# A change to a kernel

A Trainium2 kernel in raw Bass. Each change is traced through the code before it is run; then its result is given, and at the end why.

## The inputs

From the reference program:

~~~python
D_MODEL = 1024
BATCH = 1
SEQ = 512
DEPTH = 1
N_META = 16
D_MIX = D_MODEL
GLA_HEADS = 4
GLA_DK = D_MIX // 4 // GLA_HEADS
GLA_DV = D_MIX // 2 // GLA_HEADS
GLA_RANK = 16
GLA_TAU = 16.0
GLA_CHUNK = 64
GLA_PAD = GLA_CHUNK - N_META
SWA_HEADS = 8
SWA_KV_HEADS = 2
SWA_GROUP = SWA_HEADS // SWA_KV_HEADS
SWA_HD = D_MIX // 2 // SWA_HEADS
SWA_WINDOW = 128
SWA_BLOCK = 128
ROPE_DIM = SWA_HD // 4
ROPE_THETA = 500000.0
D_FF = 4 * D_MODEL
EPS = 1e-5
IN_SIZES = (GLA_HEADS * GLA_DK,
            GLA_HEADS * GLA_DK,
            GLA_HEADS * GLA_DV,
            GLA_HEADS * GLA_DV,
            GLA_RANK,
            SWA_HEADS * SWA_HD,
            SWA_KV_HEADS * SWA_HD,
            SWA_KV_HEADS * SWA_HD)
D_IN = sum(IN_SIZES)
CHUNK = 64
Q_BLOCK = 128
EPS_2 = 1e-6
DA_HEADS = 8
DA_HEAD_DIM = 64
DA_WIDTH = DA_HEADS * 2 * DA_HEAD_DIM
ROPE_THETA_2 = 10000.0
ML_HEADS = 4
ML_WIDTH = D_MODEL
ML_HEAD_DIM = ML_WIDTH // ML_HEADS
CONV_WIDTH = 4
D_FF_2 = 2816
def setup_inputs(seed=0):
    out = dict(first_inputs(seed))
    for name, value in second_inputs(seed + 1).items():
        if name != "x":
            out[name + "_2"] = value
    return out
def setup_inputs(seed=0):
    import zlib
    import numpy as np
    out = dict(_drawn_inputs(seed))
    spreads = {}
    factors = {'norm_mix_w': 2.874,
     'gla_norm_w': 5.855,
     'sinks': 64.0,
     'norm_ff_w': 3.049,
     'lambda_q1_2': 23.524,
     'lambda_k1_2': 64.0,
     'lambda_q2_2': 4.304,
     'lambda_k2_2': 2.802,
     'g_subln_2': 4.623,
     'conv_b_2': 8.0,
     'ml_skip_2': 8.0,
     'g_mlnorm_2': 7.05,
     'g_ff2_2': 3.032}
    for name, (base, spread) in spreads.items():
        noise = np.random.default_rng([zlib.crc32(name.encode()), seed]).standard_normal(out[name].shape)
        drawn = base * np.exp(spread * noise) if base else spread * noise
        out[name] = __import__('jax').numpy.asarray(drawn.astype(out[name].dtype))
    for name, factor in factors.items():
        out[name] = (out[name] * factor).astype(out[name].dtype)
    return out
~~~

## The kernel

This version passes the check below. Parts that the changes do not touch are left out, as marked.

~~~python
from contextlib import ExitStack
import numpy as np
import concourse.bass as bass
from concourse import mybir
F32 = mybir.dt.float32
F32R = mybir.dt.float32r
I32 = mybir.dt.int32
ALU = mybir.AluOpType
ACT = mybir.ActivationFunctionType
AX = mybir.AxisListType
P = 128
T = 512
META = 16
D = 1024
KT = D // P
# ... lines 16 to 24 left out
AH, AHD = 8, 64
# ... lines 26 to 40 left out
IN2 = ([("q", P * j) for j in range(8)] + [("k", D + P * j) for j in range(7)] + [("v", 2 * D + P * j) for j in range(8)]
# ... lines 42 to 57 left out
C_SIDE = C_IN2 + len(IN2)
C_QKV = C_SIDE + len(SIDE)
# ... lines 60 to 83 left out
    after = np.zeros((P, P), np.float32)
# ... lines 85 to 110 left out
def build(nc, t, out):
    ctx = ExitStack()
    with ctx:
# ... lines 114 to 117 left out
        bank = [ctx.enter_context(nc.psum_tensor(f"bank{b}", [P, T], F32)) for b in range(8)]
# ... lines 119 to 166 left out
        chunk_hi, chunk_lo, chunk_done = sem("chunk_hi"), sem("chunk_lo"), sem("chunk_done")
# ... lines 168 to 172 left out
        def s(name):
            if name not in S:
                S[name] = sem(name)
            return S[name]
# ... lines 177 to 185 left out
        def source(c):
# ... lines 187 to 197 left out
            if C_IN2 <= c < C_QKV:
                return [(cols(t["w_in_2"][0], (IN2 + SIDE)[c - C_IN2][1]), (0, P))]
# ... lines 200 to 257 left out
        tabs = sb("tabs", [P, 2, META + T])
# ... lines 259 to 264 left out
        on = [tl(41), tl(42), tl(22), tl(23)]
# ... lines 266 to 311 left out
        A, B, E = tiles(0, 8), tiles(8, 8), tiles(32, 8)
# ... lines 313 to 315 left out
        rot2 = [tiles(24, 4), tiles(28, 4), tiles(24, 4), tiles(34, 4)]
        tabs2 = tabs
# ... lines 318 to 323 left out
        xm_t = [tabs[:, k, 0:T] for k in range(2)]
        outst = [xm_t[side_index(n) % 2] if name == "xm" else tl(40 + n % 2) for n, (name, _) in enumerate(SIDE)]
        after = sb("after", [P, P])
        g32 = tl(42)
        f4, b4 = tabs[0:MH, 0, 0:T], tabs[0:MH, 1, 0:T]
# ... lines 329 to 340 left out
        obuf = [tabs[:, :, 0:T], gg[:, :, 0:T]]
# ... lines 342 to 425 left out
        def _(act):
            link = Link(act, s("act_link"))
            A_ = nc.scalar.activation
            def hi(c, static=None):
                static = c if static is None else static
                if isinstance(c, int):
                    if c >= CHUNKS:
                        return
                    if c >= SPLITS:
                        act.wait_ge(chunk_done, c - SPLITS + 1)
                else:
                    i, per, base = c
                    act.wait_ge(chunk_done, i * per + (base - SPLITS + 1))
# ... lines 439 to 441 left out
            def split_hi(n, kt, src, shift=0.0):
                if n > 0 and kt == (2 if n in BESIDE else 0):
                    act.wait_ge(chunk_done, split_last[n - 1] + 1)
# ... lines 445 to 505 left out
            def place(n):
# ... lines 507 to 509 left out
                for k0 in range(0, P, 2 * w):
                    for par_ in range(2):
                        for cp in range(2):
                            src = bank[4 + 2 * par_ + cp][:, :].rearrange("p (c h i) -> p c h i", c=2, h=2)
                            ins = A_(AT[k0:k0 + w, 2 * cp:2 * cp + 2, par_::2, k0 + w:k0 + 2 * w],
                                     src[k0:k0 + w, :, :, k0 + w:k0 + 2 * w], ACT.Copy)
# ... lines 516 to 566 left out
            def sw_exp(b, heads=range(SH)):
# ... lines 568 to 571 left out
                k0 = P if b == 0 else 0
                for u in heads:
                    link(A_(SW[m][:, u, k0:272], SW[m][:, u, k0:272], ACT.Exp, bias=nm[m][:, u:u + 1], accum_out=rs[m][:, u:u + 1]))
                if SH - 1 in heads:
                    A_(rs[m], rs[m], ACT.Copy).then_inc(s("sw_exp"), 1)
            for c, (name, c0) in enumerate(IN1):
# ... lines 578 to 603 left out
                act.wait_ge(chunk_done, c + 1)
# ... lines 605 to 675 left out
            def ffn1_group(g, chunk, last=False):
                hi(*chunk(0))
                for j in range(2):
                    act.wait_ge(chunk_done, 4 * g + (C_FF1 + j + 1))
# ... lines 680 to 686 left out
            def ffn2_group(g, base, hid0, chunk, before_first=None, in_second=None, last=False):
# ... lines 688 to 690 left out
                for j in range(2):
                    act.wait_ge(chunk_done, 6 * g + (base + 2 * j + 1))
# ... lines 693 to 729 left out
            for i, name in enumerate(("c_cos2", "c_sin2")):
                act.dma_start(tabs[:, i, 0:T], t[name]).then_inc(s("const2"), 16)
            act.dma_start(chunked, t["c_chunked"]).then_inc(s("const2"), 16)
            act.dma_start(after[:, :], t["c_after"]).then_inc(s("const2"), 16)
            def rot_dma(bt):
                src = (A, B)[bt // 2][:, 4 * (bt % 2):4 * (bt % 2) + 4, :]
                act.wait_ge(s("in2_out"), 4 * bt + 4)
                if bt == 2:
                    act.wait_ge(s("rot2_done"), 1)
                for r in (0, 64):
                    for a, b in ((0, 32), (32, 0)):
                        act.dma_start(rot2[bt][r + a:r + a + 32, :, :], src[r + b:r + b + 32, :, :])\
                            .then_inc(s(f"rot2_in{bt % 2}"), 16)
            for n, (name, c0) in enumerate(IN2):
                c, j = C_IN2 + n, c0 // P % 8
                hi(c + AHEAD)
                if n in (4, 8, 12):
                    rot_dma(n // 4 - 1)
                if name in PAIRED and c % 2 == 0:
                    continue
                act.wait_ge(chunk_done, c + 1)
                b = bank[n % 4][:, :]
                if name == "q":
                    ins = A_(A[:, j, :], b, ACT.Copy, scale=AHD ** -0.5)
                elif name == "k":
                    ins = A_(B[:, j, :], b, ACT.Copy)
                else:
                    for x in range(2):
                        ins = A_(C[:, 2 * x:2 * x + 2, (j - 1) * P:(j + 1) * P],
                                 bank[(n - 1 + x) % 4][:, :].rearrange("p (b v) -> p b v", b=2), ACT.Copy)
                        if x == 0:
                            ins.then_inc(s("in2_out"), 1)
                ins.then_inc(s("in2_out"), 1)
            def store_side(n, b):
                if n >= 2:
                    act.wait_ge(s(f"spilled{n % 2}"), 16 * (n // 2))
# ... lines 766 to 773 stand in the diff
            def group_squares(g):
                act.wait_ge(s("av_done"), 4 * (g + 1))
                for q in range(4):
                    ins = A_(oa[g % 2][:, q * P:(q + 1) * P], bank[5][:, q * P:(q + 1) * P], ACT.Square, accum_out=ass_[:, q:q + 1])
                ins.then_inc(s("ass_ready"), 1)
            def group_out(g):
                b, hh = divmod(g, 2)
                act.wait_ge(s("oat_done"), g + 1)
                A_(A[:, 4 * hh:4 * hh + 4, b * P:(b + 1) * P], bank[7][:, :].rearrange("p (h q) -> p h q", h=4), ACT.Copy,
                   scale=sc[:, 63:64]).then_inc(s("ya_out"), 1)
            def mixed_out(i):
                b = i // AH
                act.wait_ge(s("at_t"), i + 1)
                if i >= 2:
                    act.wait_ge(s("av_done"), i - 1)
                A_(amT[i % 2][:, 0:b + 1, :], bank[4][:, 0:(b + 1) * P].rearrange("p (b q) -> p b q", q=P), ACT.Copy).then_inc(s("amt_out"), 1)
            def conv_silu(kt):
                act.wait_ge(s("conv"), kt + 1)
                A_(E[:, kt, :], E[:, kt, :], ACT.Silu).then_inc(s("xc_ready"), 1)
            UNITS = NB * AH
            SILU_AT = {20: range(4), 30: range(4, KT)}
            for i in range(UNITS + 1):
                if i < UNITS:
                    b, h = divmod(i, AH)
                    N = (b + 1) * P
                    act.wait_ge(s("at_nm"), i + 1)
                    for c in range(2):
                        p = 2 * (i % 2) + c
                        ins = A_(ex[i % 2][c][:, 0:N], ex[i % 2][c][:, 0:N], ACT.Exp, bias=anm[:, p:p + 1], accum_out=asum[:, p:p + 1])
                    ins.then_inc(s("at_exp"), 1)
                    hi(C_SIDE + i + AHEAD)
# ... lines 805 to 817 left out
                if i < UNITS:
                    act.wait_ge(chunk_done, C_SIDE + i + 1)
# ... lines 820 to 826 left out
            for m in range(3):
# ... lines 828 to 831 left out
                for pair in range(2):
                    c = C_QKV + 2 * m + pair
                    hi(c + AHEAD)
                    for q in range(4):
                        if q < 3:
                            act.wait_ge(s("qkv_done"), 3 * (c - C_QKV) + q + 1)
                        else:
                            act.wait_ge(chunk_done, c + 1)
                        if c == C_QKV and q == 1:
                            act.wait_ge(s("av_done"), UNITS)
                        A_((Ct, B, Dt)[m][:, 4 * pair + q, :], bank[q][:, :], ACT.Copy).then_inc(s("qkv_out"), 1)
# ... lines 843 to 856 left out
            for i in range(8):
# ... lines 858 to 860 left out
                if second:
                    A_(Dv[b].rearrange("p (i v) -> p i v", i=2)[:, :, MHD:MHD + 1], ones[:, 0:2].unsqueeze(2), ACT.Copy)
                A_(heads, bank[i % 4][:, :].rearrange("p (h v) -> p h v", h=2), ACT.Copy).then_inc(s("vt_out"), 1)
            def pa_evac(n):
                hi(C_PA + n + AHEAD)
                act.wait_ge(chunk_done, C_PA + n + 1)
# ... lines 867 to 910 left out
            for n in range(KT):
                A_(B[:, n, :], B[:, n, :], ACT.Sigmoid)
# ... lines 913 to 941 left out
        def _(pe):
# ... lines 943 to 958 left out
            def project(c, out, static=None, filling=None, between=None):
                static = c if static is None else static
                wait_split(c)
                for kt in range(KT):
                    if filling is not None:
                        wait_high(filling, kt)
                        by_high(out, *w(static, kt), xhi[:, kt, :], kt == 0)
                        wait_low(filling, kt)
                        ins = mm(out, w(static, kt)[0], xlo[:, kt, :], start=False, stop=(kt == KT - 1))
                        continue
                    if between is not None:
                        between(kt)
                    ins = three(out, *w(static, kt), xhi[:, kt, :], xlo[:, kt, :], kt == 0, kt == KT - 1)
                return ins
            def project_two(c, outs, filling, lag, between=None):
                wait_split(c)
                for kt in range(KT + lag):
# ... lines 976 to 982 left out
                    elif kt >= lag:
                        k2 = kt - lag
                        ins = three(outs[1], *w(c + 1, k2), xhi[:, k2, :], xlo[:, k2, :], k2 == 0, k2 == KT - 1)
                        if k2 == KT - 1:
                            ins.then_inc(chunk_done, 1)
                    if kt < KT:
                        wait_low(filling, kt)
                        for n in range(2 if lag == 0 else 1):
                            ins = mm(outs[n], w(c + n, kt)[0], xlo[:, kt, :], start=False, stop=(kt == KT - 1))
                            if kt == KT - 1:
                                ins.then_inc(chunk_done, 1)
                    if between is not None:
                        between(kt)
# ... lines 996 to 1017 left out
            def idle_products(n, b=3):
                for _ in range(n):
                    mm(bank[b][:, 0:2 * P], ones[:, :], ones[:, :].unsqueeze(1).to_broadcast([P, 2, P]), start=True, stop=True)
# ... lines 1021 to 1163 left out
            def sw_score(b, n):
# ... lines 1165 to 1167 left out
                k0, at = P if b == 0 else 0, META + (b - 1) * (META + P)
                mm(out[:, k0:272], q, keys_w[r0:r0 + 64, at + k0:at + 272], start=True, stop=True).then_inc(s("sw_s"), 1)
# ... lines 1170 to 1176 left out
            def sw_turn(b, n):
# ... lines 1178 to 1187 left out
                else:
                    k0 = (0, P + META)[kb]
                    for x in range(4):
                        ins = nc.tensor.transpose(out[:, x * P:(x + 1) * P], SW[b % 2][:, 4 * g + x, k0:k0 + P], ident[:, :])
# ... lines 1192 to 1202 left out
            for c, (name, c0) in enumerate(IN1):
# ... lines 1204 to 1213 left out
                else:
                    pairs = {16: lambda kt: sw_pair(0, kt - 1) if kt % 2 else None,
                             18: lambda kt: first_turn(kt // 2) if kt % 2 and kt // 2 < len(turns(0)) else None}.get(c)
                    ins = project(c, out, between=pairs) if c else project_turning(c, out)
# ... lines 1218 to 1220 left out
                if c not in DONE_LATER:
                    ins.then_inc(chunk_done, 2 if paired or c - 1 in DONE_LATER else 1)
# ... lines 1223 to 1270 left out
            def out1_half(n, part):
# ... lines 1272 to 1281 left out
                if kt == KT - 1:
                    ins.then_inc(chunk_done, 1)
# ... lines 1284 to 1295 left out
            for n in range(4, KT):
                project(C_OUT1 + n, out1_bank(n)[:, :]).then_inc(chunk_done, 1)
            def ffn_group(g, base, per, hb, hid0, first, filling=None, static=None, before_down=None, before_third=None, before_fourth=None):
# ... lines 1299 to 1302 left out
                for j in range(2 if first else 0, n1):
# ... lines 1304 to 1309 left out
                    project(c0 + j, bank[j][:, :], static=st + j).then_inc(chunk_done, 1)
                def down(j, x):
                    ins = three(bank[(4 + x) % 8][:, :], *w(st + n1 + j, x), hidhi[:, j, :], hidlo[:, j, :], j == 0, j == 1)
                    if x == KT - 1:
                        ins.then_inc(chunk_done, 1)
# ... lines 1315 to 1375 left out
            spread(3)
            own_parts()
            ffn_group(0, C_FFA, 6, H_base["FFA"], HID0["FFA"], True, 3, C_FFA,
                      before_down=free_banks, before_third=own_total, before_fourth=lambda: spread(2))
            with pe.Fori(0, (G_FF2 - 1) // 2) as i:
                for m in range(2):
                    ffn_group(i * 2 + (1 + m), C_FFA, 6, H_base["FFA"], HID0["FFA"], False, None, C_FFA + 6 + 6 * m)
            pe.wait_ge(H_added, H_base["OUT2"] - 4)
            ada(24, 40)
            norm(4, [])
            ada_turn(2)
            idle_products(1)
            spread(4)
            ada(40, 72)
            for n, (name, _) in enumerate(IN2):
                c, out = C_IN2 + n, bank[n % 4][:, :]
                if name in PAIRED and c % 2:
                    continue
                if n == 0:
                    project_two(c, [bank[0][:, :], bank[1][:, :]], 4, 0, lambda kt: ada_turn(3) if kt == 5 else None)
                if n < 2:
                    continue
                if n >= 4:
                    pe.wait_ge(s("in2_out"), n - 3 + (name in PAIRED))
                if name in PAIRED:
                    project_pair(c, [bank[n % 4], bank[(n + 1) % 4]]).then_inc(chunk_done, 2)
                else:
                    project(c, out).then_inc(chunk_done, 1)
            UNITS = NB * AH
            def scores(i):
# ... lines 1406 to 1413 stand in the diff
                       start=True, stop=True).then_inc(s("at_s"), 1)
            def turn(i):
                pe.wait_ge(s("am_ready"), i + 1)
                if i:
                    pe.wait_ge(s("amt_out"), i)
                for kb in range(i // AH + 1):
                    ins = nc.tensor.transpose(bank[4][:, kb * P:(kb + 1) * P], am[i % 2][:, kb * P:(kb + 1) * P], ident[:, :])
                ins.then_inc(s("at_t"), 1)
            def av(i):
                b, h = divmod(i, AH)
                pe.wait_ge(s("amt_out"), i + 1)
                if h % 4 == 0 and i:
                    pe.wait_ge(s("oa_out"), i // 4)
                for kb in range(b + 1):
                    ins = mm(bank[5][:, (h % 4) * P:(h % 4 + 1) * P], amT[i % 2][:, kb, :], C[:, kb, h * P:(h + 1) * P],
                             start=(kb == 0), stop=(kb == b))
                ins.then_inc(s("av_done"), 1)
            def group_turn(g):
                pe.wait_ge(s("oa_out"), g + 1)
                if g:
                    pe.wait_ge(s("ya_out"), g)
# ... lines 1435 to 1450 stand in the diff
                else:
                    turn(i - 1)
                g, ph = divmod(i - 5, 4)
                if ph == 0 and 0 <= g < 7:
                    group_turn(g)
                if 1 <= i < UNITS:
                    av(i - 1)
            def gate_logits(m):
                for i in range(8):
                    rows = 32 * (i % 4)
                    ins = mm(bank[7][rows:rows + 8, :], wif[:, 8 * m + i, :], (Ct, B, Dt)[m][:, i, :],
                             start=(m == 0 and i < 4), stop=(m == 2 and i >= 4), skip_group_check=True)
                return ins
            for k in range(6):
                m, pair = divmod(k, 2)
                c = C_QKV + k
                wait_split(c)
                for q in range(4):
                    head, e = 2 * pair + q // 2, q % 2
                    if k:
                        pe.wait_ge(s("qkv_out"), 4 * k + q - 3)
                    for kt in range(2):
                        if k % 4 == 0 or m == 0 or m == 2:
                            pe.wait_ge(x_ready, 8 * (5 if m < 2 else 6) + 2 * head + kt + 1)
                        col = (2 * (q // 2) + kt) * MHD + e * P
                        n = 5 if m < 2 else 6
                        ins = three(bank[q][:, :], whi[:, c % SPLITS, col:col + P], wlo[:, c % SPLITS, col:col + P],
                                    split_high(n, 2 * head + kt), split_low(n, 2 * head + kt), kt == 0, kt == 1)
                    ins.then_inc(chunk_done if q == 3 else s("qkv_done"), 1)
                    if k == 0 and q == 1:
# ... lines 1481 to 1490 left out
            def pa_chunk(n):
                project(C_PA + n, bank[pa_bank[n]][:, :], filling=7 if n == 0 else None).then_inc(chunk_done, 1)
# ... lines 1493 to 1513 left out
            def pb_part(n, part):
# ... lines 1515 to 1523 left out
                if kt == KT - 1:
                    ins.then_inc(chunk_done, 1)
            def head_scores(h):
                for J in range(NB):
# ... lines 1528 to 1537 left out
                    for e in range(2):
                        ins = mm(bank[2 + i % 2][:, 0:N], B[:, 2 * h + e, J * P:(J + 1) * P], Ct[:, 2 * h + e, J * P:T],
# ... lines 1540 to 1575 left out
            for n in range(3, KT):
                if n >= 4:
                    pe.wait_ge(s("merged"), n - 3)
                project(C_PB + n, bank[n % 4][:, :]).then_inc(chunk_done, 1)
            for n in range(KT):
# ... lines 1581 to 1583 left out
                project(C_OUT2 + n, bank[n % 4][:, :], filling=9 if n == 0 else None).then_inc(chunk_done, 1)
# ... lines 1585 to 1616 left out
        def _(dve):
# ... lines 1618 to 1630 left out
            def split_lo(n, kt, src, shift=None):
# ... lines 1632 to 1634 left out
                else:
                    ins = V.scalar_tensor_tensor(out=xlo[:, kt, :], in0=src, scalar=shift, in1=xhi[:, kt, :].bitcast(F32),
                                                 op0=ALU.add, op1=ALU.subtract)
                ins.then_inc(x_ready, 1)
            def rstd_diag(k):
                dve.wait_ge(s("std_ready"), STD_NO[k])
                link(V.reciprocal(rstd4, std4))
                for half in range(2):
                    V.tensor_tensor(diag[:, 2 * half * P:2 * (half + 1) * P].rearrange("p (b q) -> p b q", b=2),
                                    ident[:, :].unsqueeze(1).to_broadcast([P, 2, P]),
                                    rstd4[:, 2 * half:2 * half + 2].unsqueeze(2).to_broadcast([P, 2, P]),
# ... lines 1646 to 1694 left out
            V.tensor_tensor(um[:, :, 0:META], bank[3][:, 0:P].rearrange("p (k t) -> p k t", k=KT),
                            g.unsqueeze(2).to_broadcast([P, KT, META]), ALU.mult).then_inc(s("um_ready"), 1)
# ... lines 1697 to 1709 left out
            link(V.tensor_tensor(msel[:, :], ident[:, 0:META], ident[:, 32:32 + META], ALU.add))
            link(V.tensor_tensor(msel[:, :], msel[:, :], ident[:, 64:64 + META], ALU.add))
            link(V.tensor_tensor(msel[:, :], msel[:, :], ident[:, 96:96 + META], ALU.add))
# ... lines 1713 to 1722 left out
            for j in range(2):
                v = tl(25)[:, 128 * j:128 * j + 128]
                link(V.tensor_tensor_reduce(junk, v[:, 0:64], v[:, 64:128], 1.0, 0.0, ALU.mult, ALU.add, lam[:, j:j + 1]))
            V.tensor_copy(junk[:, 0:1], sc[:, 1:2]).then_inc(s("lam_sums"), 1)
            dve.wait_ge(s("act_once"), ONCE["lam_exp"])
            link(V.tensor_scalar(lam[:, 4:5], lam[:, 2:3], lam[:, 3:4], LAMBDA_INIT, ALU.subtract, ALU.add))
# ... lines 1729 to 1734 left out
            def rotate(x, r, cos, sin):
                link(V.tensor_tensor(x, x, cos, ALU.mult))
                link(V.tensor_tensor(r, r, sin, ALU.mult))
                return V.tensor_tensor(x, x, r, ALU.add)
# ... lines 1739 to 1742 left out
            def diff(lv):
# ... lines 1744 to 1748 left out
                r = first[:, :, :, n - 1:n].to_broadcast([P, 2, T // (2 * n), n])
# ... lines 1750 to 1759 left out
            def head_mask():
                dve.wait_ge(s("ident_loaded"), 32)
                link(V.tensor_reduce(own_head[:, 0:8], ident[:, :].rearrange("p (u k) -> p u k", u=8), AX.X, ALU.add))
                V.tensor_copy(msel8[:, :].rearrange("p (u k) -> p u k", u=SH), msel[:, :].unsqueeze(1).to_broadcast([P, SH, META]))
                link(V.tensor_tensor(own_head[:, 8:12], own_head[:, 0:4], own_head[:, 4:8], ALU.add))
            def gate_sums():
                dve.wait_ge(s("act_once"), ONCE["softplus"])
                for j in range(2):
                    V.tensor_scalar(gg[:, j, META:], bank[5 + j][:, :], pc("b_gate", j), 0.0, ALU.add, ALU.min)
                    link(V.tensor_scalar(gg[:, j, 0:META], bank[7][:, j * META:(j + 1) * META], pc("b_gate", j), 0.0, ALU.add, ALU.min))
                link(V.tensor_tensor(T1, gg[:, :, META:], T1, ALU.subtract))
                link(V.tensor_tensor(e1m, gg[:, :, 0:META], e1m, ALU.subtract))
                for j in range(2):
                    for b in range(NB):
                        V.tensor_tensor_scan(gg[:, j, META + b * P:META + (b + 1) * P], ones[:, :], T1[:, j, b * P:(b + 1) * P],
                                             0.0, ALU.mult, ALU.add)
                    link(V.tensor_tensor_scan(gg[:, j, 0:META], ones[:, 0:META], e1m[:, j, :], 0.0, ALU.mult, ALU.add))
                V.tensor_copy(sc[:, 57:58], sc[:, 1:2]).then_inc(s("g_ready"), 1)
            def select(n):
# ... lines 1779 to 1781 left out
                m = levels[:, n, :].unsqueeze(1).unsqueeze(1).to_broadcast([P, 2, 2, P])
# ... lines 1783 to 1787 left out
            def key_diffs():
                dve.wait_ge(s("ql_ready"), len(LEVELS) - 1)
                last = bx.rearrange("p j (c t) -> p j c t", c=NB)
                V.tensor_tensor(DE[1].rearrange("p j (c t) -> p j c t", c=NB),
                                last[:, :, :, P - 1:P].to_broadcast([P, 2, NB, P]), last, ALU.subtract)
                V.tensor_tensor(e1m, gg[:, :, META - 1:META].to_broadcast([P, 2, META]), gg[:, :, 0:META],
# ... lines 1794 to 1801 left out
            def rope():
                dve.wait_ge(s("rot_in"), 8 * 16)
                link(rotate(skm, skmrot, tabs[:, 0, 0:META], tabs[:, 1, 0:META]))
                rotate(sqk, rot, *(tabs[:, i, META:].unsqueeze(1).to_broadcast([P, 5, T]) for i in range(2)))\
                    .then_inc(s("rope_done"), 1)
            def window_keys():
                dve.wait_ge(s("rope_done"), 1)
                V.tensor_copy(kw[:, :, 0:META], skm.unsqueeze(1).to_broadcast([P, NB, META]))
                V.tensor_copy(kw[:, :, META:], sqk[:, 4, :].rearrange("p (b t) -> p b t", b=NB)).then_inc(s("rope_done"), 1)
            def states():
                dve.wait_ge(s("st_done"), 1)
                for n in range(NB):
                    for j in range(2):
                        for hh in range(2):
# ... lines 1816 to 1820 left out
                            else:
                                ins = V.scalar_tensor_tensor(out=dst, in0=state[r, n - 1, j, c0:c0 + P], scalar=decay[r, j, n - 1:n],
                                                             in1=src, op0=ALU.mult, op1=ALU.add)
                    link(ins)
                V.tensor_copy(sc[:, 59:60], sc[:, 1:2]).then_inc(s("st_ready"), 1)
            def sw_mask(b):
                k0, m = P if b == 0 else 0, b % 2
                if b >= 2:
                    dve.wait_ge(s("sw_pt"), turned[b - 1])
                for n, h in enumerate(HEADS):
                    dve.wait_ge(s("sw_s"), b * SH + n + 1)
                    V.tensor_tensor_reduce(SW[m][:, h, k0:272], score_bank(b, n)[:, k0:272], window[:, k0:], 1.0,
                                           sinks[:, h:h + 1], ALU.add, ALU.max, mx[m][:, h:h + 1]).then_inc(s("sw_sd"), 1)
                dve.wait_ge(s("sw_sd"), SH * (b + 1))
                link(V.tensor_scalar(nm[m], mx[m], -1.0, None, ALU.mult))
                V.tensor_tensor(es[m], sinks[:, :], nm[m], ALU.add).then_inc(s("sw_nm"), 1)
            def sw_normalise(b):
                dve.wait_ge(s("sw_exp"), b + 1)
                rd = rden[b % 2]
                link(V.tensor_tensor(rd, rs[b % 2], es[b % 2], ALU.add))
                link(V.reciprocal(rd, rd))
                V.tensor_tensor(SWM[b % 2].rearrange("p (u k) -> p u k", u=SH), SW[b % 2][:, :, P:P + META],
                                rd.unsqueeze(2).to_broadcast([P, SH, META]), ALU.mult)
                p = SW[b % 2].rearrange("p u (c w) -> p u c w", c=2)[:, :, 1 if b == 0 else 0:, 0:P]
                rd = rd.unsqueeze(2).unsqueeze(3).to_broadcast([P, SH, 1 if b == 0 else 2, P])
# ... lines 1846 to 1898 left out
            def sw_copy(b, n):
                g, kb = turns(b)[n]
                dve.wait_ge(s("sw_pt"), turned[b] + n + 1)
                if kb == 2:
                    ins = V.tensor_tensor(PT[kb].rearrange("p (x q) -> p x q", x=4),
                                          weight_bank(b, n)[:, 0:P].unsqueeze(1).to_broadcast([P, 4, P]),
                                          own_head[:, 8:12].unsqueeze(2).to_broadcast([P, 4, P]), ALU.mult)
# ... lines 1906 to 1908 left out
            def normalise(c):
                V.tensor_tensor(on[c].rearrange("p (h v) -> p h v", h=GH), bank[4 + c][:, :].rearrange("p (h v) -> p h v", h=GH),
                                rsg[:, c * GH:(c + 1) * GH].unsqueeze(2).to_broadcast([P, GH, P]), ALU.mult).then_inc(s("on_ready"), 1)
            dve.wait_ge(s("oss"), 1)
            V.tensor_scalar(ssg, ssg, 1.0 / GDV, EPS1, ALU.mult, ALU.add).then_inc(s("ovar"), 1)
# ... lines 1914 to 1936 left out
            def sum_square(k, kt):
# ... lines 1938 to 1941 left out
                V.tensor_tensor(sq_sum, sq_sum, sq_tile(kt), ALU.add).then_inc(s("sq_summed"), 1)
            for kt in range(4, KT):
                split_lo(1, kt, mixo[kt])
            for c in range(C_OUT1, C_FF1):
# ... lines 1946 to 1952 left out
                dve.wait_ge(chunk_done, c + 1)
                V.tensor_tensor(H[:, n, :], H[:, n, :], out1_bank(n)[:, :], ALU.add).then_inc(H_added, 1)
            def add_quad(g, base, per, quad, gate, then_norm=None):
                for x in range(4 * quad, 4 * quad + 4):
# ... lines 1957 to 1960 left out
                    else:
                        dve.wait_ge(chunk_done, g * per + (base + per))
                    V.scalar_tensor_tensor(out=H[:, x, :], in0=bank[(4 + x) % 8][:, :], scalar=gate(x), in1=H[:, x, :],
                                           op0=ALU.mult, op1=ALU.add).then_inc(H_added, 1)
# ... lines 1965 to 1969 left out
            def ffn_group(g, base, per, gate, chunk, then_norm=None, before_hidden=None, before_adds=None):
# ... lines 1971 to 1974 left out
                for j in range(2):
# ... lines 1976 to 1979 left out
                    else:
                        dve.wait_ge(chunk_done, g * per + (base + 2 * j + 2))
# ... lines 1982 to 2005 left out
            def modulation(n, q0, q1, names):
# ... lines 2007 to 2009 left out
                link(V.tensor_tensor(mods[:, q0:q1].rearrange("p (r g) -> p r g", g=4), turned_,
                                     par[:, a + q0:a + q1].rearrange("p (r g) -> p r g", g=4), ALU.add))
                for n, name in names:
                    m = 3 * n + 1
                    link(V.scalar_tensor_tensor(out=gscale[:, 8 * n:8 * n + 8], in0=mods[:, 8 * m:8 * m + 8], scalar=one_col,
                                                in1=par[:, pcol[name]:pcol[name] + 8], op0=ALU.add, op1=ALU.mult))
# ... lines 2016 to 2020 left out
            def gains():
                modulation(1, 0, 24, [(0, "g_ff1_2")])
                link(V.tensor_tensor(gain23, gscale[:, 0:8], par[:, pcol["final_norm_w"]:pcol["final_norm_w"] + 8], ALU.mult))
                V.tensor_copy(sc[:, 61:62], sc[:, 1:2]).then_inc(s("mods_out"), 1)
            def own_scale():
                dve.wait_ge(s("own_out"), 2)
                for kt in range(KT):
                    ins = V.scalar_tensor_tensor(out=H[:, kt, :], in0=H[:, kt, :], scalar=pc("final_norm_w", kt), in1=own_rstd,
                                                 op0=ALU.mult, op1=ALU.mult)
                link(ins)
                V.tensor_copy(sc[:, 61:62], sc[:, 1:2]).then_inc(s("mods_out"), 1)
            take_sums(1)
            norm(3, before_use=gains)
            lo(C_FFA - 1 + AHEAD)
            ffn_group(0, C_FFA, 6, lambda x: gate_half[:, x:x + 1], lambda j: (C_FFA + j + AHEAD,),
                      before_hidden=lambda: rstd_diag(2), before_adds=own_scale)
            with dve.Fori(0, (G_FF2 - 1) // 2 - 1) as i:
                for m in range(2):
                    b0 = C_FFA + 6 + 6 * m + AHEAD
                    ffn_group(i * 2 + (1 + m), C_FFA, 6, lambda x: gate_half[:, x:x + 1], lambda j: ((i, 12, b0 + j), b0 + j))
            for g in range(G_FF2 - 2, G_FF2):
                ffn_group(g, C_FFA, 6, lambda x: gate_half[:, x:x + 1], lambda j: ffn_chunk(C_FFA + 6 * g + j + AHEAD),
                          4 if g == G_FF2 - 1 else None)
            take_sums(3)
            norm(4, before_use=lambda: modulation(2, 24, 40, [(1, "g_mix_2")]), in_loop=lambda: take_sums(4))
            lo(C_IN2 - 1 + AHEAD)
            modulation(3, 40, 72, [(2, "g_ff2_2")])
            V.tensor_copy(sc[:, 61:62], sc[:, 1:2]).then_inc(s("mods_out"), 1)
            link(V.tensor_scalar(sc[:, 63:64], pc("g_subln_2"), 1.0 - LAMBDA_INIT, None, ALU.mult))
            def rotate2(bt):
                x = (A, B)[bt // 2][:, 4 * (bt % 2):4 * (bt % 2) + 4, :]
# ... lines 2052 to 2063 stand in the diff
                V.tensor_tensor(oa[g % 2].rearrange("p (h v) -> p h v", h=4), bank[5][:, :].rearrange("p (h v) -> p h v", h=4),
                                ars[:, 0:4].unsqueeze(2).to_broadcast([P, 4, P]), ALU.mult).then_inc(s("oa_out"), 1)
            def conv(n, d):
# ... lines 2067 to 2074 stand in the diff
                    ins = V.scalar_tensor_tensor(out=E[:, n, d:], in0=x[:, 0:T - d], scalar=w, in1=E[:, n, d:],
                                                 op0=ALU.mult, op1=ALU.add)
                    if d < CONV - 1:
                        link(ins)
                    else:
                        ins.then_inc(s("conv"), 1)
            for i in range(UNITS + 1):
                if i < UNITS:
                    b, h = divmod(i, AH)
                    N = (b + 1) * P
                    p = 2 * (i % 2)
                    for c in range(2):
                        dve.wait_ge(s("at_s"), 2 * i + c + 1)
                        V.tensor_tensor_reduce(ex[i % 2][c][:, 0:N], bank[2 * c + i % 2][:, 0:N], chunked[:, T - N:], 1.0, NEG,
                                               ALU.add, ALU.max, amx[:, p + c:p + c + 1]).then_inc(s("at_sd"), 1)
                    dve.wait_ge(s("at_sd"), 2 * i + 2)
                    V.tensor_scalar(anm[:, p:p + 2], amx[:, p:p + 2], -1.0, None, ALU.mult).then_inc(s("at_nm"), 1)
                    lo(C_SIDE + i + AHEAD)
                if i < UNITS:
                    dve.wait_ge(s("at_exp"), i + 1)
                    link(V.reciprocal(ar[:, p:p + 2], asum[:, p:p + 2]))
                    link(V.tensor_tensor(ar[:, p + 1:p + 2], ar[:, p + 1:p + 2], lam[:, 5:6], ALU.mult))
                    e0, e1 = (x[:, 0:N] for x in ex[i % 2])
                    link(V.tensor_scalar(e1, e1, ar[:, p + 1:p + 2], None, ALU.mult))
                    if i >= 2:
                        dve.wait_ge(s("at_t"), i - 1)
                    V.scalar_tensor_tensor(out=am[i % 2][:, 0:N], in0=e0, scalar=ar[:, p:p + 1], in1=e1,
                                           op0=ALU.mult, op1=ALU.add).then_inc(s("am_ready"), 1)
# ... lines 2103 to 2108 stand in the diff
                for k, at in enumerate(XM_AT):
                    for d in ((0, 1), (2,), (3,))[i - at - 1] if at < i <= at + 3 else ():
                        conv(k, d)
            for kt in range(2, KT):
                split_lo(5, kt, E[:, kt, :])
            for k in range(6):
                if k == 1:
                    group_normalise(7)
                if k == 4:
                    for kt in range(KT):
                        split_lo(6, kt, Dt[:, kt, :])
                lo(C_QKV + k + AHEAD)
            for kt in range(KT):
                split_lo(7, kt, A[:, kt, :])
                if kt == 1:
                    dve.wait_ge(s("gates_done"), 1)
                    V.tensor_copy(g32, bank[7][:, :]).then_inc(s("gate_rows"), 1)
            for J, x in enumerate(R4):
                V.tensor_copy(x[:, 0:P], after[:, :])
                if J < NB - 1:
                    V.tensor_scalar(x[:, P:].rearrange("k (b p) -> k b p", p=P), ident[:, :].unsqueeze(1).to_broadcast([P, NB - 1 - J, P]),
                                    0.0, None, ALU.mult)
            dve.wait_ge(s("act_once"), ONCE["f_softplus"])
            link(V.scalar_tensor_tensor(out=l4, in0=f4, scalar=0.0, in1=l4, op0=ALU.min, op1=ALU.subtract))
            for b in range(NB):
                ins = V.tensor_tensor_scan(b4[:, b * P:(b + 1) * P], ones[0:MH, :], l4[:, b * P:(b + 1) * P], 0.0, ALU.mult, ALU.add)
            link(ins)
            dve.wait_ge(s("f4_in"), 2)
            link(V.tensor_tensor(c4, c4, b4, ALU.subtract))
            V.tensor_copy(lst, b4[:, P - 1::P])
            V.tensor_reduce(cmx, c4.rearrange("h (b t) -> h b t", b=NB), AX.X, ALU.max)
            link(V.memset(carry[:, 0:1], 0.0))
            for I in range(NB - 1):
                link(V.tensor_scalar(carry[:, I + 1:I + 2], carry[:, I:I + 1], cmx[:, I:I + 1], lst[:, I:I + 1], ALU.max, ALU.add))
# ... lines 2143 to 2150 left out
            for J in range(NB):
                d = [0.0, lst[:, J:J + 1]]
                for I in range(J + 2, NB):
                    d.append(Gd[:, 4 * J + I:4 * J + I + 1])
                    link(V.tensor_tensor(d[-1], d[-2], lst[:, I - 1:I], ALU.add))
# ... lines 2156 to 2178 left out
            for h in range(MH):
# ... lines 2180 to 2191 left out
                V.tensor_scalar(ssm[:, 0:4], ssm[:, 0:4], 1.0 / MHD, EPS2, ALU.mult, ALU.add).then_inc(s("avar"), 1)
# ... lines 2193 to 2207 left out
                for e in range(2):
                    y = E[:, 2 * h + e, :]
                    link(V.scalar_tensor_tensor(out=y, in0=bank[4 + e][:, :], scalar=pc("g_mlnorm_2", 2 * h + e), in1=y,
                                                op0=ALU.mult, op1=ALU.add))
# ... lines 2212 to 2219 left out
            for n in range(KT):
# ... lines 2221 to 2224 left out
                V.tensor_tensor(Dt[:, n, :], Dt[:, n, :], B[:, n, :], ALU.mult)
                dve.wait_ge(chunk_done, C_PB + n + 1)
                link(V.tensor_tensor(A[:, n, :], bank[n % 4][:, :], Ct[:, n, :], ALU.mult))
                V.tensor_tensor(A[:, n, :], A[:, n, :], Dt[:, n, :], ALU.add).then_inc(s("merged"), 1)
# ... lines 2229 to 2231 left out
            for n in range(KT):
# ... lines 2233 to 2237 left out
                dve.wait_ge(chunk_done, C_OUT2 + n + 1)
                V.scalar_tensor_tensor(out=H[:, n, :], in0=bank[n % 4][:, :], scalar=mods[:, 40 + n:41 + n], in1=H[:, n, :],
                                       op0=ALU.mult, op1=ALU.add).then_inc(H_added, 1)
# ... lines 2241 to 2256 left out
        def _(pool):
            G = nc.gpsimd
# ... lines 2259 to 2272 left out
            pool.dma_start(sinks[:, :], t["sinks"].to_broadcast([P, SH])).then_inc(s("const_loaded"), 16)
            for at in range(2):
                pool.dma_start(b_if[32 * at:32 * at + MH, :], t["b_if_2"][:, MH * at:MH * at + MH].rearrange("a g -> g a")).then_inc(s("const_loaded"), 16)
            for b in range(NB):
                pool.wait_ge(s(f"x_loaded{b}"), 16)
            pool.dma_start(tl(22, 2).bitcast(I32).rearrange("p (l i) -> p l i", l=8), t["c_levels"]).then_inc(s("const_loaded"), 16)
            pool.dma_start(window, t["c_window"]).then_inc(s("const_loaded"), 16)
            pool.dma_start(tabs[:, 0, :], t["c_cos1"]).then_inc(s("const_loaded"), 16)
            pool.dma_start(tabs[:, 1, :], t["c_sin1"]).then_inc(s("const_loaded"), 16)
            for j, name in enumerate(("lambda_q1_2", "lambda_k1_2", "lambda_q2_2", "lambda_k2_2")):
                pool.dma_start(tl(25)[:, 64 * j:64 * j + 64], t[name].to_broadcast([P, 64])).then_inc(s("const_loaded"), 16)
            pool.wait_ge(s("act_once"), ONCE["silu_c"])
            pool.wait_ge(x_ready, 24)
            ring = [s(f"ada_in{i}") for i in range(3)]
            total = 9 * KT
            def load(n):
                m, kt = divmod(n, KT)
                pool.dma_start(st_ada[n % 3], t["w_ada_2"][0, kt * P:(kt + 1) * P, m * D:(m + 1) * D]).then_inc(ring[n % 3], 16)
            load(0)
            load(1)
            for n in range(total):
                m, kt = divmod(n, KT)
                if n == 6 * KT:
                    pool.wait_ge(s("mods_out"), 2)
                if n + 2 < total:
                    load(n + 2)
                pool.wait_ge(ring[n % 3], 16 * (n // 3 + 1))
                acc = acc_ada[:, m * D:(m + 1) * D]
                dst = acc if kt == 0 else t_ada
                link(G.tensor_scalar(dst, st_ada[n % 3], silu_c[:, kt:kt + 1], 0.0, ALU.mult, ALU.add))
                if kt:
                    G.tensor_tensor(acc, acc, t_ada, ALU.add).then_inc(s("ada_sum"), 1)
# ... lines 2305 to 2335 stand in the diff
                pool.wait_ge(s(f"spilled{q}"), 8 * len(SIDE))
            pool.wait_ge(s("av_done"), NB * AH)
            pool.dma_start(Dt, spill["xm"].rearrange("k p t -> p k t")).then_inc(s("xm_in"), 16)
            group_rstd(7)
            def store_pa(n):
                pool.wait_ge(s("pa_out"), n + 1)
                pool.dma_start(spill["pa"][n], pa_st).then_inc(s("pa_spilled"), 16)
            def load_o(h):
                if h >= 2:
                    pool.wait_ge(s("yb_ready"), h - 1)
                pool.dma_start(obuf[h % 2], spill["op"][2 * h:2 * h + 2].rearrange("k p t -> p k t")).then_inc(s(f"o_in{h % 2}"), 16)
            for n in pa_of[0]:
                store_pa(n)
            pool.wait_ge(s("cT_ready"), 1)
            pool.wait_ge(s("R_ready"), NB)
            load_o(0)
            load_o(1)
            for h in range(MH):
                if h == MH - 1:
                    pool.wait_ge(s("kq_done"), MH * NB)
                    for dst, name in ((B, "ga"), (Ct, "gb")):
                        pool.dma_start(dst, spill[name].rearrange("k p t -> p k t")).then_inc(s("gates_in"), 16)
                for n in pa_of[h + 1]:
                    store_pa(n)
                if h + 2 < MH:
                    load_o(h + 2)
            pool.wait_ge(s("pa_spilled"), 16 * KT)
            pool.wait_ge(s("hnT_done"), MH)
            pool.dma_start(Dt, spill["pa"].rearrange("k p t -> p k t")).then_inc(s("pa_in"), 16)
_INS = ['x', 'meta_tokens', 'norm_mix_w', 'w_in', 'w_gate_up', 'b_gate', 'gla_norm_w', 'sinks', 'w_out', 'norm_ff_w',
        'w_ff1', 'w_ff2', 'final_norm_w', 'c_2', 'w_ada_2', 'b_ada_2', 'g_ff1_2', 'w1_gate_2', 'w1_up_2', 'w1_down_2',
# ... lines 2367 to 2383 left out
~~~

## The check

Each version is built for the chip and then run in the instruction-level simulator with its race detector on. The run must end, and the outputs must be finite and agree with the reference within bounds. A version can fail by a data race, a semaphore race, a deadlock, NaN or inf, wrong values, a read of memory that it has not written, or a refusal by the build. The simulator fills memory that was never written with NaN and refuses most reads of bytes that still belong to an earlier tile.

## Change 1, to the kernel above

~~~diff
--- before.py
+++ after.py
@@ -766,8 +766,7 @@
                 if n in XM_AT:
                     k = XM_AT.index(n)
                     if k < 2:
-                        act.wait_ge(s("rot2_done"), 3)
-                        act.wait_ge(s("key_turned"), 4)
+                        act.wait_ge(s("rot2_done"), 5)
                     else:
                         act.wait_ge(s("conv"), k - 1)
                 A_(outst[n], b, ACT.Copy).then_inc(s("side_out"), 1)
@@ -1406,8 +1405,8 @@
                 b, h = divmod(i, AH)
                 if i >= 2:
                     pe.wait_ge(s("at_sd"), 2 * (i - 1))
-                if 4 <= i < AH:
-                    pe.wait_ge(s("key_turned"), i - 3)
+                if i == AH - 1:
+                    pe.wait_ge(s("rot2_done"), 5)
                 for c in range(2):
                     r = slice(64 * c, 64 * c + 64)
                     mm(bank[2 * c + i % 2][:, 0:(b + 1) * P], A[r, h, b * P:(b + 1) * P], B[r, h, 0:(b + 1) * P],
@@ -1435,16 +1434,18 @@
                 for q in range(4):
                     ins = nc.tensor.transpose(bank[7][:, q * P:(q + 1) * P], oa[g % 2][:, q * P:(q + 1) * P], ident[:, :])
                 ins.then_inc(s("oat_done"), 1)
-            pe.wait_ge(s("in2_out"), len(IN2))
-            pe.wait_ge(s("rot2_done"), 3)
+            def first_scores(kt):
+                if kt == 2:
+                    pe.wait_ge(s("in2_out"), len(IN2))
+                    pe.wait_ge(s("rot2_done"), 4)
+                    scores(0)
+                    scores(1)
             pe.wait_ge(s("mods_out"), 3)
-            scores(0)
-            scores(1)
             for i in range(UNITS + 1):
                 if i < UNITS:
                     if i:
                         pe.wait_ge(s("side_out"), i)
-                    project(C_SIDE + i, bank[6][:, :], between=(lambda kt: turn(i - 1) if kt == KT // 2 else None) if i else None).then_inc(chunk_done, 1)
+                    project(C_SIDE + i, bank[6][:, :], between=(lambda kt: turn(i - 1) if kt == KT // 2 else None) if i else first_scores).then_inc(chunk_done, 1)
                     if i % 2 and i + 1 < UNITS:
                         scores(i + 1)
                         scores(i + 2)
@@ -2052,12 +2053,18 @@
                 r = rot2[bt]
                 dve.wait_ge(s(f"rot2_in{bt % 2}"), 64 * (bt // 2 + 1))
                 rotate(x, r, *(tabs[:, i, 0:T].unsqueeze(1).to_broadcast([P, 4, T]) for i in range(2))).then_inc(s("rot2_done"), 1)
+            def rotate2_keys(k0, k1):
+                dve.wait_ge(s("rot2_in3"), 64 if k0 == 4 else 128)
+                rotate(B[:, k0:k1, :], rot2[3][:, k0 - 4:k1 - 4, :],
+                       *(tabs[:, i, 0:T].unsqueeze(1).to_broadcast([P, k1 - k0, T]) for i in range(2))).then_inc(s("rot2_done"), 1)
             for n in range(len(IN2)):
                 lo(C_IN2 + n + AHEAD)
                 if n in (6, 10, 14):
                     if n == 6:
                         dve.wait_ge(s("const2"), 64)
                     rotate2(n // 4 - 1)
+                if n == 20:
+                    rotate2_keys(4, 7)
             UNITS = NB * AH
             def group_normalise(g):
                 dve.wait_ge(s("group_rstd"), g + 1)
@@ -2067,8 +2074,6 @@
                 x = xm_t[n % 2]
                 w = pc("conv_w_2", 8 * (CONV - 1 - d) + n)
                 if d == 0:
-                    if n == 2:
-                        dve.wait_ge(s("key_turned"), 4)
                     dve.wait_ge(s("side_out"), XM_AT[n] + 1)
                     link(V.tensor_scalar(E[:, n, :], x, w, pc("conv_b_2", n), ALU.mult, ALU.add))
                 else:
@@ -2103,6 +2108,8 @@
                 if i == UNITS - 1:
                     for kt in range(2):
                         split_lo(5, kt, E[:, kt, :])
+                if i == 2:
+                    rotate2_keys(7, 8)
                 g, ph = divmod(i - 5, 4)
                 if ph == 0 and 0 <= g < 7:
                     group_normalise(g)
@@ -2305,31 +2312,21 @@
                     pool.wait_ge(s("ada_sum"), (KT - 1) * m + kt)
                     if kt == KT - 1:
                         G.tensor_copy(sc[:, 62:63], sc[:, 1:2]).then_inc(s("ada_acc"), 1)
-            pool.wait_ge(s("in2_out"), len(IN2))
-            for r in (0, 64):
-                for a, b in ((0, 32), (32, 0)):
-                    pool.dma_start(rot2[3][r + a:r + a + 32, :, :], B[r + b:r + b + 32, 4:8, :]).then_inc(s("rot2_in3"), 16)
-            def rotate_key(h):
-                x, r = B[:, h, :], rot2[3][:, h - 4, :]
-                if h == 4:
-                    pool.wait_ge(s("rot2_in3"), 64)
-                    pool.wait_ge(s("const2"), 64)
-                link(G.tensor_tensor(x, x, tabs[:, 0, 0:T], ALU.mult))
-                link(G.tensor_tensor(r, r, tabs[:, 1, 0:T], ALU.mult))
-                G.tensor_tensor(x, x, r, ALU.add).then_inc(s("key_turned"), 1)
+            for done, k0, k1 in ((15, 4, 7), (len(IN2), 7, 8)):
+                pool.wait_ge(s("in2_out"), done)
+                for r in (0, 64):
+                    for a, b in ((0, 32), (32, 0)):
+                        pool.dma_start(rot2[3][r + a:r + a + 32, k0 - 4:k1 - 4, :], B[r + b:r + b + 32, k0:k1, :])\
+                            .then_inc(s("rot2_in3"), 16)
             def group_rstd(g):
                 pool.wait_ge(s("ass_ready"), g + 1)
                 link(G.tensor_scalar(ass_[:, 4:8], ass_[:, 0:4], 1.0 / P, EPS2, ALU.mult, ALU.add))
                 G.tensor_tensor(ars[:, 0:4], ass_[:, 4:8], ars[:, 4:8], ALU.pow).then_inc(s("group_rstd"), 1)
-            pool.wait_ge(s("in2_out"), 1)
             link(G.memset(ars[:, 4:8], -0.5))
-            rotate_key(4)
             for n, (name, _) in enumerate(SIDE):
                 g, ph = divmod(n - 5, 4)
                 if ph == 0 and 0 <= g < 7:
                     group_rstd(g)
-                if 1 <= n <= 3:
-                    rotate_key(4 + n)
                 pool.wait_ge(s("side_out"), n + 1)
                 pool.dma_start(spill[name][side_index(n)], outst[n]).then_inc(s(f"spilled{n % 2}"), 16)
             for q in range(2):
~~~

### Trace

1. Hunks in diff order.
 - ACT `store_side`: for `k < 2` the waits `rot2_done` 3 and `key_turned` 4 become `rot2_done` 5 (guards `tabs`, the `xm_t` buffers).
 - PE `scores`: the per-head `key_turned` wait becomes `rot2_done` 5 at `i == 7`.
 - PE: `scores(0)` and `scores(1)` move inside `project(C_SIDE)` at kt 2, behind `in2_out` 24 and `rot2_done` 4 (banks 0 to 3 and 6).
 - DVE: new `rotate2_keys(4, 7)` at n 20 and `rotate2_keys(7, 8)` at i 2 (B, `rot2[3]`, `tabs`, `rot2_in3`, `rot2_done`).
 - DVE `conv`: the `key_turned` wait is removed.
 - Pool: two rounds of four DMAs behind `in2_out` 15 and 24; `rotate_key` and one `in2_out` wait are removed.

2. What does `in2_out` 15 mean? The printed start of `IN2` is eight q, seven k (j 0 to 6), then v. Each q or k gives one increment, so 15 means A[0:8] and B[0:7] are written. A v pair gives two. The rest of the list is left out; the changed code expects B[7] last, and 8+7+8+1 = 24 fits the old `len(IN2)` use. Round one reads B 4:7, complete at 15. Round two reads B 7, written at 24.

3. Are the `rot2[3]` bytes free at 15 rather than 24? `rot2[3]` is tiles 34 to 37, which are E[2:6]. During IN2 the printed code writes A, B, C and `rot2` in tiles 24 to 31. `in2_out` 15 also implies PE has passed its `ada` reads and `ada_turn(3)`, which precede or sit in the first IN2 project. The printed lines show no live user.

4. Counts of `rot2_done`. DVE gives 1, 2, 3 at n 6, 10, 14, then 4 at n 20 and 5 at i 2. PE's wait of 4 therefore covers A and B 0 to 6. `scores(2)` to `scores(6)` use heads 2 to 6, all covered. `scores(7)` is issued at PE i 5 and waits for 5; `scores(15)` comes later on the same queue. DVE writing B[:, 7] at i 2 overlaps PE reads of other heads only.

5. Deadlock round PE? `project(C_SIDE)` stops at kt 2 for `in2_out` 24. ACT at n 23 runs `hi(C_IN2+23+AHEAD)`, which needs `chunk_done` at C_SIDE+AHEAD-SPLITS. With AHEAD below SPLITS (definitions left out), that is at most C_SIDE-1, already reached by PE. DVE at n 20 needs 64 from Pool, which needs ACT's n 14. None of these needs the stopped project.

6. Deadlock round ACT? `store_side(XM_AT[0])` waits for 5, which DVE gives after its i 2 work, needing `at_exp` 3 from ACT i 2. If XM_AT[0] were 1, this would lock. `XM_AT` is left out, but the version that passes waited there for `key_turned` 4, and Pool gave that only after `side_out` 3. Stores 0, 1 and 2 therefore precede the first xm store, so XM_AT[0] is at least 3. ACT has passed its i 2 exponentials by then. DVE i 2 needs scores(2), issued at PE i 1, which needs `side_out` 1. PE i 5 stops for 5 with scores(2) long issued. No cycle.

7. `tabs` overwrite: xm stores write `tabs[:, k, 0:T]`. All five rotations finish before `rot2_done` 5, and ACT waits for it at k 0 and 1. `const2` 64 was awaited by DVE at n 6.

8. The removed wait in `conv`: conv for n 2 writes E[2], tile 34, and n 5 writes tile 37. Both rotations precede on DVE, since the first xm conv comes at i ≥ 4. Round two's DMA into tile 37 was awaited with 128.

9. Banks: project fills bank 6; the scores use banks 0, 2, then 1, 3. `in2_out` 24 shows ACT evacuated banks 0 to 3. Bank 6 is behind `mods_out` 3, still awaited first. The skill's PSUM page clears bits only in the written bank and quadrants, so `start=True` scores leave bank 6's open group alone.

10. Operand check: x and r are [P,3,T] and [P,1,T], tables broadcast to match, all SBUF from partition 0. `rotate` links both products before the add. Pool's `ars` memset still follows `in2_out` 24.

11. Can the wait of 64 on `rot2_in3` be met by round two? The DMA page warns that two DMAs in flight on one semaphore mix their counts. Pool does not wait for its first round between rounds. Ordering would have to run through DVE: `lo(C_IN2+n+AHEAD)` then, at n 20, the wait. If AHEAD is 2, `lo` of chunk 23 comes after the wait, so PE's last k chunk, `in2_out` 24 and round two are all behind it.

12. If AHEAD is 3, `lo` of chunk 23 precedes the wait and that path does not order them. A second path exists: ACT at n 23 calls `hi` of chunk 26 before its increment. That needs the staged weights of chunk 26, whose buffer must be released by an earlier `lo`. With two stages that is `lo` of chunk 24, at n 21, behind the wait. With three or more stages nothing printed orders it. AHEAD, the stage count and the body of `hi` are left out, so this place stays open.

13. Weighing: waits, liveness, banks and deadlock paths close. The riskiest new access is `rotate2_keys(4, 7)` reading `rot2[3]` behind `rot2_in3` 64; what closes it is the `lo` sequence after n 20, under either depth setting above. If the depths are larger, a semaphore race is met first, on every schedule as an unordered increment. The printed lines do not establish it, so a pass is forecast narrowly, with C as the alternative.

Verdict before the run: it passes the check (chance of passing: 56 in 100).

### Result

The version failed with a semaphore race.

~~~text
SemaphoreRace: Pool (I-12884) increments semaphore 245:rot2_in3 from 64 to 80 and is not ordered after DVE (I-10947)'s wait for it >= 64, which can be met by Pool (I-12879) (incremented it to 16), Pool (I-12880) (incremented it to 32), Pool (I-12881) (incremented it to 48), Pool (I-12882) (incremented it to 64) and also by Pool (I-12880) (incremented it to 32), Pool (I-12881) (incremented it to 48), Pool (I-12882) (incremented it to 64) and this update: on hardware the wait may pass after either.
~~~

## Trying a fix

Steps 11 and 12 found this: Pool's second-round DMA I-12884 raises `rot2_in3` from 64 to 80, unordered after DVE I-10947's wait for 64 or after I-12880, I-12881 and I-12882. Each round needs its own semaphore; waiting between rounds would needlessly stop Pool.

~~~diff
--- before.py
+++ after.py
@@ -2055,5 +2055,5 @@
                 rotate(x, r, *(tabs[:, i, 0:T].unsqueeze(1).to_broadcast([P, 4, T]) for i in range(2))).then_inc(s("rot2_done"), 1)
             def rotate2_keys(k0, k1):
-                dve.wait_ge(s("rot2_in3"), 64 if k0 == 4 else 128)
+                dve.wait_ge(s(f"rot2_in{k0}"), 64)
                 rotate(B[:, k0:k1, :], rot2[3][:, k0 - 4:k1 - 4, :],
                        *(tabs[:, i, 0:T].unsqueeze(1).to_broadcast([P, k1 - k0, T]) for i in range(2))).then_inc(s("rot2_done"), 1)
@@ -2318,5 +2318,5 @@
                     for a, b in ((0, 32), (32, 0)):
                         pool.dma_start(rot2[3][r + a:r + a + 32, k0 - 4:k1 - 4, :], B[r + b:r + b + 32, k0:k1, :])\
-                            .then_inc(s("rot2_in3"), 16)
+                            .then_inc(s(f"rot2_in{k0}"), 16)
             def group_rstd(g):
                 pool.wait_ge(s("ass_ready"), g + 1)
~~~

`rot2_in4` and `rot2_in7` each receive exactly four increments of 16, so each wait for 64 needs its whole round and nothing later can meet it. The two names replace `rot2_in3` and the unused `key_turned`, so the semaphore count stays as before change 1. No wait is added that could lock. The remaining risk is a hidden race on tiles 34 to 37, whose earlier users are partly left out, or a fault on `tabs`; a pass is more likely. Chance of passing: 86 in 100.

The patched version passed the check.

The run confirms that one semaphore per round removes the race and that no second fault shows; the patched version was not run on a chip. It cures the fault, adds no wait and gives up no part of the change. The cause misreads one list: the message has I-12880, I-12881 and I-12882 "and also" the update, so they help meet the wait with I-12879's increment missing. The doubt about tiles 34 to 37 was a guess at left-out lines.

## Why change 1 failed

The Trainium skill's page "DMA: Bandwidth & Descriptors" decides the case: DMAs in flight that share one semaphore mix their counts, and nothing orders DMAs across the engines. A later increment is safe when it is ordered after the wait, or after the increments that the wait counted; round two had neither. If one first-round DMA is late, `rotate2_keys(4, 7)` can multiply stale rows of `rot2[3]`. A chip could thus be harmed, but only if that DMA is still unfinished when increments of round two, which waits for later projections, arrive. Before the change, a single round of four fed `pool.wait_ge(s("rot2_in3"), 64)`, so 64 was the full total.

The trace in hindsight. Step 11 asked the right question and cited the right warning. Step 12 left the place open, and step 13 then let it pass on left-out depths, saying that the `lo` sequence closes it; the run shows that it does not. The printed code gave stronger grounds for a failure: the only guard on round two is `in2_out` at `len(IN2)`, an ACT count, and DVE's wait at `n == 20` sits after `lo(C_IN2 + n + AHEAD)`, so splits that run ahead can let PE and ACT go on. No printed line makes Pool await its first round or DVE's `rot2_done` between the rounds.

Step 13's "on every schedule as an unordered increment" holds: the order is missing on every schedule, while the early pass of the wait happens only on some. Step 6 also holds: `rotate_key(7)` ran after Pool's wait for `side_out` 3 and before its wait for `side_out` 4, so stores 0 to 2 precede the first xm store.

To carry over. When one batch of DMAs on a semaphore is split into two, check that something orders every second-batch increment after the wait for the first batch's total, or after the increments which that wait counted; without it, add that order or give each batch its own semaphore.
